# A change to a kernel

A Trainium2 kernel in Tile. Each change is traced through the code before it is run; then its result is given, and at the end why.

## The inputs

From the reference program:

~~~python
D_MODEL = 2048
BATCH = 1
SEQ = 256
DEPTH = 2
HEAD_DIM = 128
ROPE_THETA = 10000.0
BLOCK_Q = 128
EPS = 1e-6
NEG_INF = -1e30
A_HEADS = 8
A_KV_HEADS = 2
IDX_HEADS = 16
IDX_DIM = 128
IDX_TOPK = 256
CONV_CH = 1024
CONV_WIDTH = 31
C_HEADS = 8
N_BRANCH = 3
A_WIDTH = A_HEADS * HEAD_DIM
A_KV_WIDTH = A_KV_HEADS * HEAD_DIM
C_WIDTH = C_HEADS * HEAD_DIM
SPLITS = (A_WIDTH, A_KV_WIDTH, A_KV_WIDTH, A_WIDTH,
          IDX_HEADS * IDX_DIM, IDX_DIM, IDX_HEADS,
          2 * CONV_CH, CONV_CH,
          C_WIDTH, C_WIDTH, C_WIDTH, C_WIDTH,
          N_BRANCH * D_MODEL)
IN_WIDTH = sum(SPLITS)
kernel_name = "hybrid_dsa_conformer_stickbreak_block"
_drawn_inputs = setup_inputs
def setup_inputs(seed: int = 0) -> dict:
    key = jax.random.key(seed)
    ks = jax.random.split(key, 14)
    f32 = jnp.float32
    nrm = lambda k, shape, scale: jax.random.normal(k, shape, f32) * scale
    return {
        "x": nrm(ks[0], (BATCH, SEQ, D_MODEL), 1.0),
        "norm_w": 1.0 + nrm(ks[1], (DEPTH, D_MODEL), 0.02),
        "w_in": nrm(ks[2], (DEPTH, D_MODEL, IN_WIDTH), D_MODEL ** -0.5),
        "conv_w": nrm(ks[3], (DEPTH, CONV_WIDTH, 1, CONV_CH), CONV_WIDTH ** -0.5),
        "conv_b": nrm(ks[4], (DEPTH, CONV_CH), 0.01),
        "conv_ln_w": 1.0 + nrm(ks[5], (DEPTH, CONV_CH), 0.02),
        "conv_ln_b": nrm(ks[6], (DEPTH, CONV_CH), 0.01),
        "w_a_out": nrm(ks[7], (DEPTH, A_WIDTH, D_MODEL), A_WIDTH ** -0.5),
        "w_b_out": nrm(ks[8], (DEPTH, CONV_CH, D_MODEL), CONV_CH ** -0.5),
        "w_c_out": nrm(ks[9], (DEPTH, C_WIDTH, D_MODEL), C_WIDTH ** -0.5),
        "w_out": nrm(ks[10], (DEPTH, D_MODEL, D_MODEL), (2.0 * D_MODEL) ** -0.5),
        "final_norm_w": 1.0 + nrm(ks[11], (D_MODEL,), 0.02),
    }
def setup_inputs(seed=0):
    import zlib
    import numpy as np
    out = dict(_drawn_inputs(seed))
    spreads = {}
    factors = {'norm_w': 4.499, 'conv_b': 8.0, 'conv_ln_w': 8.0, 'conv_ln_b': 8.0, 'final_norm_w': 2.91}
    for name, (base, spread) in spreads.items():
        noise = np.random.default_rng([zlib.crc32(name.encode()), seed]).standard_normal(out[name].shape)
        drawn = base * np.exp(spread * noise) if base else spread * noise
        out[name] = __import__('jax').numpy.asarray(drawn.astype(out[name].dtype))
    for name, factor in factors.items():
        out[name] = (out[name] * factor).astype(out[name].dtype)
    return out
~~~

## The kernel

This version passes the check below. Parts that the changes do not touch are left out, as marked.

~~~python
from contextlib import ExitStack, contextmanager, nullcontext
from functools import partial
import concourse.bass as bass
import concourse.tile as tile
from concourse import mybir
from concourse._compat import with_exitstack
F32 = mybir.dt.float32
F32R = mybir.dt.float32r
AF = mybir.ActivationFunctionType
ALU = mybir.AluOpType
AX = mybir.AxisListType
P = 128
S = 256
NT = S // P
D = 2048
KD = D // P
CW = 1024
KC = CW // P
DEPTH = 2
NH = 8
NIH = 16
TOPK = 64
TAPS = 31
# ... lines 24 to 30 stand in the diff
EPS = 1e-6
NEG = -1e30
TAKEN = -3e38
# ... lines 34 to 38 left out
O_QC, O_KC, O_VC, O_ZC, O_G = 7824, 8848, 9872, 10896, 11920
P_CW, P_CB, P_LW, P_LB, P_END = 0, 248, 256, 264, 272
C_NW, C_ID, C_ONE, C_CB, C_SM, C_UP, C_COS, C_SIN, C_PR = (
# ... lines 42 to 44 left out
def trunk(ctx: ExitStack, tc: tile.TileContext, x, w_in, xt, w_a, w_b, w_c, w_out,
          fnw, consts, out):
    nc = tc.nc
    cp = ctx.enter_context(tc.tile_pool(name="consts", bufs=1))
    wp = ctx.enter_context(tc.tile_pool(name="weights", bufs=1))
    sp = ctx.enter_context(tc.tile_pool(name="slots", bufs=1))
    tp = ctx.enter_context(tc.tile_pool(name="temps", bufs=1))
    dp = ctx.enter_context(tc.tile_pool(name="scratch", bufs=1, space=bass.MemoryType.DRAM))
    ap = ctx.enter_context(tc.tile_pool(name="acc", bufs=2, space=bass.MemoryType.PSUM))
    mp = ctx.enter_context(tc.tile_pool(name="mm", bufs=2, space=bass.MemoryType.PSUM))
# ... lines 55 to 62 left out
    x0n = cp.tile([P, C_ID + S], F32, name="x0n")
    idle = tp.tile([P, P], F32, tag="dg", bufs=1, name="idle")
    nc.vector.memset(idle, 0.0)
    eps = cp.tile([P, 1], F32, name="eps")
    nc.vector.memset(eps, EPS)
# ... lines 68 to 73 stand in the diff
    smask2 = heads(cst[:, C_SM:C_SM + P], 2)
    cos1, sin1 = cst[:, C_COS:C_COS + S], cst[:, C_SIN:C_SIN + S]
    cos2, sin2 = heads(cos1, 2), heads(sin1, 2)
    uid = [0]
    def nm(s):
        uid[0] += 1
        return f"{s}_{uid[0]}"
    def slot(dt=F32):
        return sp.tile([P, KC, S], dt, tag="s8", bufs=13, name=nm("s8"))
    def big():
        return [slot(), slot()]
    def at(b, k):
        return b[k // KC][:, k % KC, :]
    def parts(n):
        return [slot(F32R).rearrange("p (k w) t -> p k w t", w=2) for _ in range(n // 4)]
    class Lazy(list):
        def __init__(self, n, make):
            super().__init__([None] * n)
            self.make = make
# ... lines 93 to 102 left out
    def split_at(b, k, n, src, ts=slice(0, S)):
        split(hi(b, k, n, ts), lo(b, k, n, ts), src)
    def mm_tile():
        return mp.tile([P, 1024], F32, tag="mm", name=nm("mm"))
    def acc_tile():
        return ap.tile([P, 512], F32, tag="acc", bufs=4, name=nm("acc"))
    def t4():
        return tp.tile([P, 1024], F32, tag="t4", bufs=4, name=nm("t4"))
    def ev():
        return tp.tile([P, 512], F32, tag="ev", bufs=3, name=nm("ev"))
    def small(w=16, bufs=8):
        return tp.tile([P, w], F32, tag=f"sm{w}", bufs=bufs, name=nm("sm"))
    waiting = []
# ... lines 116 to 122 left out
    pending = []
# ... lines 124 to 127 left out
    def step_on(e):
        with behind():
            try:
                e[0] = count[0] + next(e[1])
            except StopIteration:
                pending.remove(e)
# ... lines 134 to 150 left out
    def drain(after):
        if hold[0]:
            return
        while waiting and waiting[0][0] <= 0:
            with issue_after(after.ins):
                for f in waiting.pop(0)[1]:
                    f()
            break
        for it in waiting:
            it[0] -= 1
    def flush():
        with issue_after(newest_parts[1].ins):
            while waiting:
                for f in waiting.pop(0)[1]:
# ... lines 165 to 167 left out
    def load_unit(w, k0, kn, segs, dst=None):
        n = sum(c for _, c in segs)
        raw = wp.tile([P, kn, n], F32, tag="raw", bufs=RAWS, name=nm("raw"))
        if dst is None:
            dst = (wp.tile([P, kn, n], F32R, tag=t, bufs=3, name=nm(t)) for t in ("wh", "wl"))
        count[0] += 1
        with tc.high_priority():
            o = 0
            for c0, c in segs:
# ... lines 177 to 180 left out
                else:
                    with queued():
                        dma = nc.sync.dma_start(raw[:, :, o:o + c], src)
# ... lines 184 to 187 left out
                with queued():
                    first[0] = nc.sync.dma_start(cst, consts)
        return (raw, *dst)
# ... lines 191 to 200 stand in the diff
        low(u)
        return u[1:]
    def mult(o, lhsT, rhs, start, stop):
        newest[0] = nc.tensor.matmul(o, lhsT, rhs, start=start, stop=stop, skip_group_check=True)
        return newest[0]
    def chunk_T(w, c0, n, act, nk):
        nf = n // P
        acc = [acc_tile() for _ in range(nf)]
        ku = min(8, 1024 // n)
        for k0 in range(0, nk, ku):
# ... lines 211 to 216 left out
            for k in range(ku):
                for f in range(nf):
                    mm = mult(acc[f][:, :S], wl[:, k, f * P:(f + 1) * P], hi(act, k0 + k)[:, 0, :],
# ... lines 220 to 237 left out
    def turned(srcs, use, later=LATER, tmp=None):
        n = len(srcs)
        if tmp is None:
            tmp = tp.tile([P, n * 512], F32, tag="zt", bufs=1, name=nm("zt"))
        c = srcs[0].shape[1]
        z = away([v.rearrange("p (k e) -> p k e", e=P) for v in srcs], tmp[:, :n * c])
        def rest():
            y = tp.tile([P, n * 512], F32, tag="zy", bufs=1, name=nm("zy"))
            y = y[:, :n * c].rearrange("p (u k i) -> p u k i", u=n * 4, i=32)
            back(z, y)
            yield later - 2
            yield from use(y)
        pending.append([count[0] + 2, rest()])
# ... lines 251 to 254 left out
    def chunk_F(w, c0, act, nk, use, later=LATER):
# ... lines 256 to 267 left out
    def chunk_first(act, units, accs=None, ks=(0, KD)):
        acc = accs or token_accs()
        for k0 in range(*ks, 2):
# ... lines 271 to 274 left out
            for m, (n, (k, w_)) in enumerate(order):
                if between and m == (at or [len(ks)])[0]:
                    between()
                j, i = ((0, 0), (0, 1), (1, 0))[n]
                for t in range(NT):
                    mm = mult(acc[t], part(act, i, k, 1, slice(t * P, (t + 1) * P))[:, 0, :], w_[j],
                              k == 0 and n == 0, k == KD - 1 and n == 2)
            background(mm)
        return acc
    def token_products(accs, n, w_, act, k0, ku, nk, ts):
        for i, j in ((0, 0), (1, 0), (0, 1)):
            for t, acc in zip(ts, accs):
                for k in range(ku):
                    a = part(act, i, k0 + k, 1, slice(t * P, (t + 1) * P))[:, 0, :]
                    mm = mult(acc[:, :n], a, w_[j][:, k, :], k0 + k == 0 and i == 0 and j == 0,
                              k0 + k == nk - 1 and j == 1)
        return mm
    def token_accs():
        return [acc_tile() for _ in range(NT)]
    def wide_accs():
        mm = mm_tile()
        return [mm[:, t * 512:(t + 1) * 512] for t in range(NT)]
    def chunk_N(w, segs, act, nk, ku=2, accs=None, ks=None):
        n = sum(c for _, c in segs)
        if accs is None:
            accs = token_accs()
        for k0 in range(*(ks or (0, nk)), ku):
            background(token_products(accs, n, unit(w, k0, ku, segs), act, k0, ku, nk, range(NT)))
        return accs
    def pieces(n):
        v = tp.tile([P, 512], F32R, tag="ev", bufs=3, name=nm("ev"))
        return v[:, :n], v[:, 256:256 + n]
    class Step:
        def __init__(self, load, mm, cost=1.0, late=False):
            self.load, self.mm, self.cost, self.late = load, mm, cost, late
            self.raw = self.parts = None
            self.events = []
        def at(self, offset, f, early=False):
            self.events.append((offset, early, f))
# ... lines 314 to 321 stand in the diff
        st = Step(lambda: raw_unit(w, k0, c0), None)
        def mm(w_):
            for i, j in ((0, 0), (1, 0), (0, 1)):
                for t, bank in enumerate(banks()):
                    for k in range(2):
                        a = part(act, i, k0 + k, 1, slice(t * P, (t + 1) * P))[:, 0, :]
                        m = mult(bank, a, w_[j][:, k, :], start and i + j + k == 0, stop and j == 1 and k == 1)
            return m
        st.mm = mm
        return st
    def once(make):
        kept = []
        def get():
            if not kept:
                kept.append(make())
            return kept[0]
        return get
    def chunk_steps(w, c0, act, nk, done, banks=None, ks=None, delay=1):
        banks = once(banks or token_accs)
        ks = ks or range(0, nk, 2)
        steps = [plain(w, k0, c0, act, banks, k0 == ks[0], k0 == ks[-1]) for k0 in ks]
# ... lines 343 to 349 stand in the diff
                if n not in banks:
                    banks[n] = acc_tile()
                return banks[n]
# ... lines 353 to 373 stand in the diff
            def product(name, a, k0, t, to, start, load, late=False):
                for h in range(2):
                    def mm(w_, h=h):
                        for i, j in ((0, 0), (1, 0), (0, 1)):
                            for k in range(2):
                                m = mult(bank(to), part(a, i, k0 + h * 2 + k, 1, slice(t * P, (t + 1) * P))[:, 0, :],
                                         w_[j][:, k, :], start and h + i + j + k == 0, False)
                        return m
                    self.steps[name, h] = Step(partial(load, h), mm, 0.5, late)
# ... lines 383 to 411 stand in the diff
        lists = {n: list(v) for n, v in named.items() if isinstance(v, list)}
        out = []
        for word in spec.split():
            n, _, many = word.partition("*")
            if n in lists:
                for _ in range(int(many or 1)):
                    out.append(lists[n].pop(0))
            else:
                g, p = n.split(".")
                out += [named[g][p, h] for h in range(2)] if len(p) == 2 else [named[g][p[:2], "ab".index(p[2])]]
        assert not any(lists.values()), {n: len(v) for n, v in lists.items()}
        return out
    def run(steps, extra=()):
        n = len(steps)
        events = {}
        for i, st in enumerate(steps):
            for off, early, f in st.events:
                events.setdefault((max(i + off, -PARTS), early), []).append(f)
# ... lines 430 to 448 stand in the diff
            mm = steps[s].mm(steps[s].parts[1:])
            for f in events.pop((s, False), ()):
                f()
            background(mm)
        for key in sorted(events):
            for f in events[key]:
                f()
        return [st.parts for st in steps[n:]]
    def rsqrt_mean(ssum, n, buf=None):
        w_ = ssum.shape[-1]
# ... lines 459 to 461 left out
        with tc.high_priority(offset=URGENT):
# ... lines 463 to 472 left out
    def diag_cols(r):
        h, l = pair(S)
        with tc.high_priority(offset=URGENT):
            for t in range(NT):
                ts, rt = slice(t * P, (t + 1) * P), r[:, t:t + 1]
# ... lines 478 to 484 left out
        return tuple(tp.tile([P, n], F32R, tag=t, bufs=1, name=nm(t)) for t in ("ph", "pl"))
# ... lines 486 to 496 left out
    def rope(acc, *dsts):
# ... lines 498 to 500 left out
        with tc.high_priority():
# ... lines 502 to 507 left out
            for dst in dsts:
                two = isinstance(dst, tuple)
# ... lines 510 to 528 left out
    def gate(c0, o, b, w, hx, done=None):
        for k in range(0, KC, 4):
            chunk_F(w, c0 + k * P, hx, KD, partial(gate_use, k, o, b, (lambda k=k: done.count(k // 4) < NT) if done is not None else None),
                    LATER + 2 if k else LATER - 1)
# ... lines 533 to 539 left out
    def x_squares(xc, ssq, q, ts, offset=URGENT):
        n = xc[0].shape[-1]
        sq = ev()
        with tc.high_priority(offset=offset):
            for xt, t in zip(xc, ts):
                nc.scalar.activation(sq[:, :n], xt, AF.Square, accum_out=ssq[:, t, q:q + 1])
    def x_parts_F(xn, k, nw, y):
# ... lines 547 to 553 left out
        with tc.high_priority(offset=URGENT):
            nc.vector.reduce_sum(s, ssq, axis=AX.X)
        return s
    x1 = dp.tile([NT, P, D], F32, name="x1")
    def next_x():
        return Lazy(KD // KC, slot), Lazy(KD // 4, lambda: parts(4)[0])
    xn = next_x()
    def load_x(k, n=2):
        with tc.high_priority(offset=URGENT), queued():
            first[0] = nc.sync.dma_start(xn[0][k // KC][:, k % KC:k % KC + n, :], xt[:, C_ID + k * S:C_ID + (k + n) * S].rearrange("p (k t) -> p k t", t=S))
    with tc.high_priority(offset=URGENT), queued():
        first[0] = nc.sync.dma_start(x0n, xt[:, :C_ID + S])
# ... lines 566 to 573 stand in the diff
        hx = parts(KD)
        xT, ux = xn
        rb = tp.tile([P, S], F32, tag="rb", bufs=1, name=nm("rb"))
        seg = [[(O_UG, 512)], [(O_UA, 512)]]
        with tc.manual_schedule(engines={nc.vector.engine}), ExitStack() as order:
            def scale_x(i):
                k = i * 2
                xs = xT[k // KC][:, k % KC:k % KC + 2, :]
                if layer:
# ... lines 583 to 633 left out
            def next_unit(k0):
                _, wh, wl = ready.pop(0)
# ... lines 636 to 683 left out
            def start_0(k0):
                if k0 == 0:
# ... lines 686 to 695 left out
                    raw, wh, wl = u = loaded.pop(0)
# ... lines 697 to 736 left out
            if layer == 0:
                ga, ua = both = token_accs(), token_accs()
# ... lines 739 to 742 left out
            else:
                order.close()
                ga, ua = both = token_accs(), token_accs()
# ... lines 746 to 789 left out
        def use_i(h, e, y, qi=qi, qi0=qi0, indexed=indexed):
# ... lines 791 to 797 left out
            nc.scalar.copy(s[64:128], e[0:64])
# ... lines 799 to 803 left out
            nc.vector.tensor_add(e[:, :, TOPK:], e[:, :, TOPK:], s[:, :, TOPK:])
            split(*(v[:, h:h + 4, :] for v in qi), e[:, :, TOPK:])
            indexed.append(h)
# ... lines 807 to 814 stand in the diff
            yield from rope_F(kiT, y)
            split(*ki, kiT)
        def key_index_values():
            a = chunk_N(w, [(O_KI, P + NIH), (O_VA, 256)], hx, KD)
            turned([v[:, :P] for v in a], use_ki, LATER - 3)
            for t in range(NT):
                with tc.high_priority():
                    split(va[0][:, t, :], va[1][:, t, :], a[t][:, P + NIH:P + NIH + 256])
# ... lines 823 to 829 left out
        for h in range(0, NIH, 4):
            if h == NIH - 4:
                key_index_values()
            acc = token_accs()
            low_ = mm_tile().rearrange("p (f t) -> p f t", f=4)[:, :, :S - TOPK]
            for k0 in range(0, KD, 2):
                wh, wl = unit(w, k0, 2, [(O_QI + h * P, 512)])
                for k in range(2):
                    kk = k0 + k
                    for i in range(2):
                        mult(acc[0], part(hx, i, kk, 1, slice(P, S))[:, 0, :], wh[:, k, :], kk + i == 0,
                             kk == KD - 1 and i == 1)
                    mult(acc[1], hq[:, kk, :], wh[:, k, :], kk == 0, kk == KD - 1)
                for k in range(2):
                    kk = k0 + k
                    for f in range(4):
                        mm = mult(low_[:, f, :], wl[:, k, f * P:(f + 1) * P], hi(hx, kk)[:, 0, TOPK:],
                                  kk == 0 and f % 2 == 0, kk == KD - 1)
                background(mm)
            e = t4()[:, :4 * (S - TOPK)].rearrange("p (k t) -> p k t", k=4)
# ... lines 850 to 856 stand in the diff
        bias = {}
        def choose(sc, bs, cb, rows):
            for _ in range(TOPK // 8):
                m8 = small(8)[rows, :]
                nc.vector.max(m8, sc)
                nc.vector.match_replace(sc, m8, sc, TAKEN)
            nc.vector.tensor_scalar(bs, sc, -2e38, NEG, op0=ALU.is_gt, op1=ALU.mult)
            nc.vector.tensor_tensor(bs, bs, cb, op=ALU.min)
        def index_first(qi0=qi0, kiT=kiT, wi2=wi2, bias=bias, indexed=indexed):
# ... lines 866 to 873 stand in the diff
                                 start=True, stop=True)
            rl = t4()
            nc.scalar.activation(rl, ps, AF.Relu)
            for i in range(NIH // 2):
                r_ = rl[:, i * P:(i + 1) * P]
                if i == 0:
                    nc.vector.tensor_scalar(sc, r_, wi2[:, :1], None, op0=ALU.mult)
                else:
                    nc.vector.scalar_tensor_tensor(sc, r_, wi2[:, i:i + 1], sc, op0=ALU.mult, op1=ALU.add)
            yield 4
            up = slice(TOPK, P)
            nc.scalar.copy(bs[up, :P], sc[:TOPK, :])
            nc.vector.tensor_add(sc[up, :], sc[up, :], bs[up, :P])
            nc.vector.tensor_add(sc[up, :], sc[up, :], cb[up, :])
            choose(sc[up, :], bs[up, :P], cb[up, :], up)
            nc.vector.tensor_copy(bs[:TOPK, :P], cb[:TOPK, :])
            bias[0] = bs
        def index(qi=qi, ki=ki, wi=wi, bias=bias, indexed=indexed):
# ... lines 892 to 899 stand in the diff
                    hd = g * 4 + q
                    for n, (i, j) in enumerate(((0, 0), (0, 1), (1, 0))):
                        nc.tensor.matmul(ps[:, q * S:(q + 1) * S], qi[i][:, hd, :], ki[j][:, 0, :],
                                         start=n == 0, stop=n == 2)
                rl = t4()
                nc.scalar.activation(rl, ps, AF.Relu)
                for q in range(4):
                    hd = g * 4 + q
                    nc.vector.scalar_tensor_tensor(sc, rl[:, q * S:(q + 1) * S], wi[:, hd:hd + 1],
# ... lines 909 to 922 left out
        qcT = slot()
        def use_q(h, y, qcT=qcT):
# ... lines 925 to 929 left out
        def attend(t, cs, qaT=qaT, roped=roped, kaT=kaT, qk=qk, va=va, bias=bias, attended=attended):
# ... lines 931 to 933 left out
            while True:
                wait = roped.get(cs[-1] * 4, count[0]) + (3 if t else 12) - count[0]
# ... lines 936 to 959 left out
            mx, sm = small(nh), small(nh)
# ... lines 961 to 972 left out
            ph, pl = pair(1024)
# ... lines 974 to 997 left out
        ga = parts(KC)
# ... lines 999 to 1001 left out
        for j in range(2):
            a = chunk_N(w, [(O_VC + j * 512, 512)], hx, KD)
            for t in range(NT):
                with tc.high_priority():
                    nc.scalar.copy(vcr[:, t, j * 512:(j + 1) * 512], a[t])
        finish()
        settle()
        def diag(b):
            return (b[:, :512].rearrange("p (h t) -> p h t", h=2)[:, :, 0:P],
# ... lines 1011 to 1018 stand in the diff
                split(*kp, kcT[:, h0:h0 + 4, 0:P])
            yield 2
            pss = [mm_tile() for _ in range(2)]
            for h in range(4):
                for n, (i, j) in enumerate(((0, 0), (0, 1), (1, 0))):
                    nc.tensor.matmul(pss[h // 2][:, h % 2 * S:(h % 2 + 1) * S], kp[i][:, h, :], qp[j][:, h, :],
# ... lines 1025 to 1029 left out
            for ps in pss:
                nk, lb = t4(), t4()
# ... lines 1032 to 1046 left out
            for nk, lb in pairs:
# ... lines 1048 to 1058 left out
                    nc.tensor.matmul(pc[:, 512:768], upper_r, v[:, 512:768], start=i == 0, stop=i == 1)
                nc.vector.tensor_sub(lb[:, :768], lb[:, :768], pc[:, :768])
                nc.scalar.activation(lb[:, :768], lb[:, :768], AF.Exp)
# ... lines 1062 to 1069 stand in the diff
                for g, (_, lb) in enumerate(pairs):
                    split(*(v[:, g * 512:(g + 1) * 512] for v in wp_), lb[:, :512])
            yield 3
            po = mm_tile()
            for q in range(4):
                for n, (i, j) in enumerate(((0, 0), (0, 1), (1, 0))):
                    nc.tensor.matmul(po[:, q * S:(q + 1) * S], vp[i][:, q * P:(q + 1) * P],
# ... lines 1077 to 1097 left out
        def conv_norm(cv=cv, pr=pr):
            yT = sp.tile([P, KC, S + PAD], F32, tag="yT", bufs=1, name=nm("yT")).rearrange("p k t -> p (k t)")
            red = [yT[:, i * S:(i + 1) * S] for i in range(4)]
            sums = red[2:]
            for i in range(2):
                nc.vector.tensor_reduce(red[i], cv[:, i * 4:i * 4 + 4, :].rearrange("p c t -> p t c"), op=ALU.add, axis=AX.X)
# ... lines 1104 to 1110 stand in the diff
            for i in range(2):
                cs = cv[:, i * 4:i * 4 + 4, :]
                nc.vector.tensor_sub(cs, cs, heads(ps[:, :S], 4))
                sq = t4()
                nc.scalar.activation(sq.rearrange("p (c t) -> p c t", c=4), cs, AF.Square)
                yield 1
                nc.vector.tensor_reduce(sums[i], sq.rearrange("p (c t) -> p t c", c=4), op=ALU.add, axis=AX.X)
# ... lines 1118 to 1124 stand in the diff
            r = rsqrt_mean(ps[:, :S], 1, yT[:, 4 * S:8 * S])
            yield 1
            for i in range(2):
# ... lines 1128 to 1130 left out
                sg = t4()
# ... lines 1132 to 1140 left out
        def mg(j, t, mgs=mgs):
            return mgs[j // 2][:, j % 2, t, :]
        mx = Lazy(KD // 4, lambda: parts(4)[0])
        mf = Lazy(1, slot)
        def use_m(j, y, mx=mx, mf=mf):
# ... lines 1146 to 1149 left out
        def gated(g, sg):
            for t in range(NT):
                nc.scalar.activation(sg[t], g[t], AF.Sigmoid)
        def merge(b, j, y, sg):
            for t in range(NT):
                dst = mg(j, t)
                if b == 0:
                    nc.vector.tensor_mul(dst, y[t], sg[t])
# ... lines 1158 to 1167 stand in the diff
                gated(g, sg)
            if j == 0:
                settle()
# ... lines 1171 to 1176 stand in the diff
            ssq = small(8).rearrange("p (t j) -> p t j", t=NT)
            xfr = Lazy(NT, lambda: slot().rearrange("p a b -> p (a b)"))
            fwl = Lazy(1, lambda: slot().rearrange("p a b -> p (a b)"))
        else:
            ssq = small(8).rearrange("p (t j) -> p t j", t=NT)
            xn = next_x()
        nwn = cst[:, C_NW + (DEPTH - 1) * KD:C_NW + DEPTH * KD]
        def residual(c0, n):
            xc = t4()[:, :NT * n].rearrange("p (t d) -> p t d", t=NT)
# ... lines 1186 to 1190 left out
        def emit_x(xc, accs, q, c0, ts):
            n = xc.shape[-1]
            with tc.high_priority(offset=URGENT):
                for a_, t in zip(accs, ts):
                    nc.vector.tensor_add(xc[:, t, :], a_, xc[:, t, :])
            if last:
                sq = ev()
                for t in ts:
                    with tc.high_priority(offset=URGENT):
                        nc.scalar.activation(sq[:, :n], xc[:, t, :], AF.Square, accum_out=ssq[:, t, q:q + 1])
# ... lines 1201 to 1208 stand in the diff
                nc.scalar.dma_start(x1[:, :, c0:c0 + n].rearrange("t p d -> p t d"), xc)
        def differences(x8, sums, ks):
            h = len(ks)
            (a11, a12), (a21, a22) = ([x8[i][:, :, t * P:(t + 1) * P] for i in range(2)] for t in range(NT))
# ... lines 1213 to 1218 left out
        sums = parts(KC)
        for ks in ((0, 1), (2, 3)):
            x8 = t4().rearrange("p (k t) -> p k t", t=S)
            for i in range(2):
                nc.vector.tensor_add(x8[:, i * 2:i * 2 + 2, :], hi(hx, i * 4 + ks[0], 2).bitcast(F32), lo(hx, i * 4 + ks[0], 2).bitcast(F32))
            differences([x8[:, i * 2:i * 2 + 2, :] for i in range(2)], sums, ks)
        gb = Lazy(KC // 4, lambda: parts(4)[0])
        wc, wb, wo = w_c[layer], w_b[layer], w_out[layer]
        held = {}
        def keep_gate(b, j, g):
            sg = held[b, j] = t4().rearrange("p (t d) -> p t d", t=NT)
            gated(g, [sg[:, t, :] for t in range(NT)])
        def merged(b, j, y):
            sg = held.pop((b, j))
            merge(b, j, y, [sg[:, t, :] for t in range(NT)])
            if b == 1:
                turned([mg(j, t) for t in range(NT)], partial(use_m, j), LATER - 3)
        kept_x, acc3 = {}, once(lambda: [mm_tile()[:, :512] for _ in range(NT)])
        def output(q, banks, k0):
            if last and q == 3:
                return [plain(wo, k, q * 512, mx, acc3, k == 0, False) for k in range(0, KC, 2)]
            def finished():
                xc = kept_x.pop(q)
                emit_x(xc, banks(), q, q * 512, list(range(NT)))
                store_x(xc, q * 512)
            def ask():
                kept_x[q] = residual(q * 512, 512)
            banks = once(banks or wide_accs)
# ... lines 1247 to 1253 stand in the diff
                     for k0 in range(KC, KD, 2)] for i in range(2)]
            for i in range(2):
                rest[i][-1].at(1, lambda i=i: keep_gate(b, j + i, [g.bank(v) for v in ("XY", "ZW")[i]]))
            return g, rest[0], rest[1]
        def products(b, wy, j, gx):
            return chunk_steps(wy, j * 512, gx, KC, partial(merged, b, j), wide_accs)
        def gate_steps(c0, o, b, done):
            out = []
            for k in range(0, KC, 4):
                def use(y, k=k):
                    return gate_use(k, o, b, done, y)
                out += chunk_steps(w, c0 + k * P, hx, KD, lambda a, use=use, k=k: turned(a, use, LATER + 2 if k else LATER - 1))
            return out
        def norm():
            flush()
            start(conv_norm())
        p0 = 0 if last else 2
        osums = Lazy(2, lambda: parts(4)[0])
        def output_sums():
# ... lines 1273 to 1285 stand in the diff
        o = Seven(wo, p0 * 512, mx, osums)
        qs = {}
        for q in range(4):
# ... lines 1289 to 1310 stand in the diff
            extra = [plain(w_in[layer + 1], k0, O_UG, None, None, False, False) for k0 in range(0, 2 * PRE, 2)]
        order = ExitStack()
        pass
        pass
        early_parts = run(steps, extra)
# ... lines 1316 to 1320 left out
        with tc.high_priority(offset=URGENT):
            nc.vector.reduce_sum(known, ssq[:, :, :3], axis=AX.X)
            nc.vector.tensor_scalar(half, known, -0.5 / D, -0.5 * EPS, op0=ALU.mult, op1=ALU.add)
            nc.vector.tensor_scalar(known, known, 1.0 / D, EPS, op0=ALU.mult, op1=ALU.add)
        c0, n = 1536, 512
        xc = residual(c0, n)
        accs = acc3()
        oh, ol = ([slot(F32R).rearrange("p (k a) t -> p k (a t)", a=2) for _ in range(2)] for _ in range(2))
        for k0 in range(0, KC, 2):
            ks = slice(k0 % 4, k0 % 4 + 2)
            unit(w_out[layer], KC + k0, 2, [(c0, n)], dst=(oh[k0 // 4][:, ks, :], ol[k0 // 4][:, ks, :]))
        for t in range(NT):
            m, r, b = (small(1) for _ in range(3))
            kn, hf, ss = known[:, t:t + 1], half[:, t:t + 1], ssq[:, t, 3:4]
            if t < NT - 1:
                for h in range(2):
                    token_products([accs[t]], n, (oh[h], ol[h]), mx, KC + h * 4, 4, KD, [t])
                emit_x(xc, [accs[t]], 3, c0, [t])
            else:
                token_products([accs[t]], n, (oh[0], ol[0]), mx, KC, 4, KD, [t])
                token_products([accs[t]], n, (oh[1], ol[1]), mx, KC + 4, 2, KD - 2, [t])
                with tc.high_priority(offset=URGENT):
                    nc.vector.tensor_add(xc[:, t, :], accs[t], xc[:, t, :])
                sa, kn, hf = (small(1) for _ in range(3))
                sq = ev()
                for j, (pt, s_) in enumerate(((acc_tile(), sa), (acc_tile(), ss))):
                    js = slice(j * 256, (j + 1) * 256)
                    for q, (i, v) in enumerate(((0, oh), (1, oh), (0, ol))):
                        for k in range(2):
                            mult(pt[:, :256], part(mx, i, KD - 2 + k, 1, slice(t * P, (t + 1) * P))[:, 0, :],
                                 v[1][:, 2 + k, js], q == 0 and k == 0, q == 2 and k == 1)
                    with tc.high_priority(offset=URGENT):
# ... lines 1353 to 1418 left out
~~~

## The check

Each version is built for the chip and then run in the instruction-level simulator with its race detector on. The run must end, and the outputs must be finite and agree with the reference within bounds. A version can fail by a data race, a semaphore race, a deadlock, NaN or inf, wrong values, a read of memory that it has not written, or a refusal by the build. The simulator fills memory that was never written with NaN and refuses most reads of bytes that still belong to an earlier tile. Tile gives a tile its slot at its first write; tiles of one tag take their slots in the order in which the code first writes them, while other ready work may be reordered; a deadlock over slots is found when the kernel is built.

## Change 1, to the kernel above

~~~diff
--- before.py
+++ after.py
@@ -24,7 +24,7 @@
 PRE = 2
 RAWS = 5
 PARTS = 2
-LOADS = 4
+LOADS = 5
 LATER = 10
 URGENT = 10 ** 6
 PAD = TAPS - 1
@@ -68,6 +68,10 @@
     ident = cst[:, C_ID:C_ID + P]
     upper = cst[:, C_UP:C_UP + P]
     ones = cst[:, C_ONE:C_ONE + P]
+    ar = cp.tile([P, 2048], F32, name="ar")
+    ar_ka = ar[:, :512].rearrange("p (c t) -> p c t", t=S)
+    ar_ki = ar[:, 512:768].rearrange("p (c t) -> p c t", t=S)
+    ar_sc, ar_bs = ([ar[:, o + i * S:o + (i + 1) * S] for i in range(2)] for o in (768, 1280))
     upper_r, ones_r = (cp.tile([P, P], F32R, name=n) for n in ("upper_r", "ones_r"))
     def heads(a, n):
         return a.unsqueeze(1).to_broadcast([a.shape[0], n, a.shape[-1]])
@@ -191,10 +195,11 @@
     def high(u):
         with tc.high_priority():
             newest_parts[0] = nc.scalar.copy(u[1], u[0])
-    def low(u):
+    def low(u, more=True):
         with tc.high_priority():
             newest_parts[1] = sub = nc.vector.tensor_sub(u[2], u[0], u[1].bitcast(F32))
-        drain(sub)
+        if more:
+            drain(sub)
     def unit(*args, **kw):
         u = load_unit(*args, **kw)
         high(u)
@@ -314,8 +319,16 @@
             return self
     def source(w, k0, kn, c0, n=512):
         return w[k0 * P:(k0 + kn) * P, c0:c0 + n].rearrange("(k p) c -> p k c", p=P)
+    def va_pair():
+        v = sp.tile([P, 2, NT, 2 * P], F32R, tag="va", bufs=1, name=nm("va"))
+        return [v[:, i] for i in range(2)]
+    ring = [0]
     def raw_unit(w, k0, c0):
-        raw = wp.tile([P, 2, 512], F32, tag="raw", bufs=RAWS, name=nm("raw"))
+        ring[0] += 1
+        if ring[0] % (RAWS + 1):
+            raw = wp.tile([P, 2, 512], F32, tag="raw", bufs=RAWS, name=nm("raw"))
+        else:
+            raw = sp.tile([P, 2, 512], F32, tag="va", bufs=1, name=nm("va"))
         nc.sync.dma_start(raw, source(w, k0, 2, c0))
         return raw
     def plain(w, k0, c0, act, banks, start, stop, nk=2):
@@ -343,7 +356,7 @@
         steps[-1].at(delay, lambda: done(banks()))
         return steps
     class Seven:
-        def __init__(self, w, c0, act, sums, added=()):
+        def __init__(self, w, c0, act, sums, added=("P1", "P4")):
             self.banks = banks = {}
             self.steps = {}
             def bank(n):
@@ -353,21 +366,17 @@
             self.bank = bank
             def block(k, n, h):
                 return source(w, k * 4 + h * 2, 2, c0 + n * 512)
-            twos = {}
+            homes = [ar[:, h * 1024:(h + 1) * 1024].rearrange("p (k c) -> p k c", k=2) for h in range(2)]
+            third = {}
             def two(h):
-                g = "pl" if h else "ph"
-                twos[h] = tp.tile([P, 1024], F32, tag=g, bufs=1, name=nm(g)).rearrange("p (k c) -> p k c", k=2)
-                nc.sync.dma_start(twos[h], block(0, 1, h))
+                nc.sync.dma_start(homes[h], block(0, 1, h))
             def more(h, k, n):
-                nc.gpsimd.dma_start(twos[h], block(k, n, h), accum_op=ALU.add)
-            fourth = {}
-            def four(h):
-                fourth[h] = raw_unit(w, 4 + h * 2, c0 + 512)
-            def plus(h):
-                nc.vector.tensor_add(twos[h], twos[h], fourth[h])
-            third = {}
+                nc.gpsimd.dma_start(homes[h], block(k, n, h), accum_op=ALU.add)
+            def plus(h, name):
+                nc.vector.tensor_add(homes[h], homes[h], self.steps[name, h].raw)
             def three(h):
-                third[h] = wp.tile([P, 2, 512], F32, tag="raw", bufs=RAWS, name=nm("raw"))
+                g = ("ph", "pl")[h]
+                third[h] = tp.tile([P, 1024], F32, tag=g, bufs=1, name=nm(g)).rearrange("p (k c) -> p k c", k=2)
                 nc.sync.dma_start(third[h], block(0, 1, h))
             def and_more(h):
                 nc.gpsimd.dma_start(third[h], block(1, 1, h), accum_op=ALU.add)
@@ -383,29 +392,37 @@
             def unit_of(k, n):
                 return lambda h: raw_unit(w, k * 4 + h * 2, c0 + n * 512)
             product("M1", act, 0, 0, "X", True, unit_of(0, 0))
-            product("M5", sums, 4, 1, "W", True, lambda h: twos[h], True)
-            product("M6", sums, 0, 0, "Y", False, lambda h: twos[h], True)
+            product("M5", sums, 4, 1, "W", True, lambda h: homes[h], True)
+            product("M6", sums, 0, 0, "Y", False, lambda h: homes[h], True)
             product("M2", act, 4, 0, "X", False, unit_of(1, 0))
             product("M7", sums, 0, 1, "Y", False, lambda h: third[h], True)
             product("M3", sums, 4, 0, "Z", False, unit_of(1, 1))
-            product("M4", act, 4, 1, "Y", False, lambda h: twos[h], True)
+            product("M4", act, 4, 1, "Y", False, lambda h: homes[h], True)
+            st = self.steps
             for h in range(2):
-                st = self.steps
-                st["M5", h].at(-PARTS - 8, partial(two, h), True)
-                st["M5", h].at(-PARTS - 5, partial(more, h, 0, 0), True)
-                if "M6" in added:
-                    st["M6", h].at(-PARTS - 5, partial(four, h), True)
-                    st["M6", h].at(-PARTS, partial(plus, h), True)
+                st["M5", h].at(-PARTS - 9, partial(two, h), True)
+                if "P1" in added:
+                    st["M1", h].at(-PARTS + 1, partial(plus, h, "M1"), True)
                 else:
-                    st["M5", h].at(-PARTS + 1, partial(more, h, 1, 1), True)
-                st["M6", h].at(-PARTS + 1, partial(more, h, 1, 0), True)
-                st["M7", h].at(-PARTS - 7, partial(three, h), True)
+                    st["M5", h].at(-PARTS - 5, partial(more, h, 0, 0), True)
+                st["M5", h].at(-PARTS + 1, partial(more, h, 1, 1), True)
+                if "P4" in added:
+                    st["M2", h].at(-PARTS + 1, partial(plus, h, "M2"), True)
+                else:
+                    st["M6", h].at(-PARTS + 1, partial(more, h, 1, 0), True)
+                st["M7", h].at(-PARTS - 8, partial(three, h), True)
                 st["M7", h].at(-PARTS - 4, partial(and_more, h), True)
-            st["M1", 1].at(1, lambda: nc.scalar.copy(bank("Y"), bank("X")))
             held = once(ev)
-            st["M5", 1].at(1, lambda: nc.scalar.copy(held(), bank("W")))
-            st["M6", 1].at(1, lambda: nc.vector.tensor_sub(bank("Z"), held(), bank("Y")))
-            st["M7", 1].at(1, lambda: nc.vector.tensor_sub(bank("W"), held(), bank("Y")))
+            def copied(n, get):
+                with tc.high_priority(offset=URGENT):
+                    nc.scalar.copy(get(), bank(n))
+            st["M1", 1].at(0, partial(copied, "X", lambda: bank("Y")))
+            st["M5", 1].at(0, partial(copied, "W", held))
+            def fork(n):
+                with tc.high_priority(offset=URGENT):
+                    nc.vector.tensor_sub(bank(n), held(), bank("Y"))
+            st["M6", 1].at(0, partial(fork, "Z"))
+            st["M7", 1].at(0, partial(fork, "W"))
         def __getitem__(self, key):
             return self.steps[key]
     def gather(spec, **named):
@@ -430,19 +447,19 @@
         steps = [*steps, *extra]
         got = 0
         for s in range(-PARTS, n):
-            for f in events.pop((s, True), ()):
-                f()
             while got < len(steps) and got <= s + PARTS + LOADS:
                 if not steps[got].late:
                     steps[got].raw = steps[got].load()
                 got += 1
+            for f in events.pop((s, True), ()):
+                f()
             if s + PARTS < len(steps):
                 st = steps[s + PARTS]
                 if st.raw is None:
                     st.raw = st.load()
                 st.parts = (st.raw, *(wp.tile([P, 2, 512], F32R, tag=t, bufs=3, name=nm(t)) for t in ("wh", "wl")))
                 high(st.parts)
-                low(st.parts)
+                low(st.parts, st.cost == 1)
             if s < 0:
                 continue
             count[0] += steps[s].cost
@@ -566,8 +583,6 @@
     load_x(1, 1)
     ssq = None
     for layer in range(DEPTH):
-        while len(pending) > 1:
-            step_on(pending[0])
         w = w_in[layer]
         nw = (cst if layer else x0n)[:, C_NW + layer * KD:C_NW + (layer + 1) * KD]
         pr = cst[:, C_PR + layer * P_END:C_PR + (layer + 1) * P_END]
@@ -807,8 +822,8 @@
         hq = slot(F32R).rearrange("p a (b t) -> p (a b) t", t=P)
         for v in range(KD // 4):
             nc.scalar.copy(hq[:, v * 4:v * 4 + 4, :].rearrange("p k (w t) -> p k w t", w=2), hx[v][:, :, :, TOPK:P])
-        kiT = sp.tile([P, 1, S], F32, tag="kiT", bufs=1, name=nm("kiT"))
-        va = [sp.tile([P, NT, 2 * P], F32R, tag=v, bufs=1, name=nm(v)) for v in ("vah", "val")]
+        kiT = ar_ki
+        va = va_pair()
         wi = small(NIH, 2)
         wi2 = tp.tile([P, NIH // 2], F32, tag="wi2", bufs=1, name=nm("wi2"))
         def use_ki(y, ki=ki, kiT=kiT):
@@ -850,7 +865,7 @@
             with tc.high_priority():
                 nc.scalar.copy(e, low_)
             turned(acc, partial(use_i, h, e), LATER + 1 if h < NIH - 4 else LATER - 2)
-        kaT = sp.tile([P, 2, S], F32, tag="kaT", bufs=1, name=nm("kaT"))
+        kaT = ar_ka
         rope(chunk_T(w, O_KA, 256, hx, KD), kaT)
         qk = slot(F32R)
         split(qk[:, 0:2, :], qk[:, 2:4, :], kaT)
@@ -866,8 +881,7 @@
             while len(indexed) < NIH // 4:
                 yield 1
             cb = cst[:, C_CB + P:C_CB + S]
-            sc = tp.tile([P, S], F32, tag="sc", bufs=2, name=nm("sc"))[:, :P]
-            bs = tp.tile([P, S], F32, tag="bias", bufs=2, name=nm("bias"))
+            sc, bs = ar_sc[0][:, :P], ar_bs[0]
             ps = mm_tile()
             for i in range(NIH // 2):
                 nc.tensor.matmul(ps[:, i * P:(i + 1) * P], qi0[:, i * P:(i + 1) * P], kiT[:, 0, :P],
@@ -892,8 +906,7 @@
             while len(indexed) < NIH // 4:
                 yield 1
             cb = cst[:, C_CB:C_CB + S]
-            sc = tp.tile([P, S], F32, tag="sc", bufs=2, name=nm("sc"))
-            bs = tp.tile([P, S], F32, tag="bias", bufs=2, name=nm("bias"))
+            sc, bs = ar_sc[1], ar_bs[1]
             for g in range(NIH // 4):
                 ps = mm_tile()
                 for q in range(4):
@@ -1011,8 +1024,7 @@
                     b[:, 512:768].rearrange("p (h t) -> p h t", h=2))
         stuck = []
         def stick(h0, stuck=stuck, qcT=qcT, kcT=kcT, vcr=vcr, diag=diag):
-            kp = [sp.tile([P, NT, 2 * P], F32R, tag=v, bufs=1, name=nm(v)).rearrange("p a (b t) -> p (a b) t", t=P)
-                  for v in ("vah", "val")]
+            kp = [v.rearrange("p a (b t) -> p (a b) t", t=P) for v in va_pair()]
             qp = [v.rearrange("p (h t) -> p h t", h=4) for v in pair(1024)]
             with behind():
                 split(*qp, qcT[:, h0:h0 + 4, :])
@@ -1062,8 +1074,7 @@
                 for d in diag(lb):
                     nc.vector.tensor_mul(d, d, smask2)
             yield 2
-            vp = [sp.tile([P, NT, 2 * P], F32R, tag=v, bufs=1, name=nm(v)).rearrange("p a b -> p (a b)")
-                  for v in ("vah", "val")]
+            vp = [v.rearrange("p a b -> p (a b)") for v in va_pair()]
             wp_ = pair(1024)
             with behind():
                 split(*vp, vcr[:, 0, h0 * P:(h0 + 4) * P])
@@ -1104,7 +1115,7 @@
                 yield 1
             nc.vector.tensor_add(red[0], red[0], red[1])
             vs = mean_parts(red[0])
-            yield 3
+            yield 8
             ps = mm_tile()
             summed_parts(ps[:, :S], vs)
             yield 1
@@ -1118,7 +1129,7 @@
                 yield 1
             nc.vector.tensor_add(sums[0], sums[0], sums[1])
             vs = mean_parts(sums[0])
-            yield 4
+            yield 8
             ps = mm_tile()
             summed_parts(ps[:, :S], vs)
             yield 1
@@ -1158,10 +1169,7 @@
                 else:
                     nc.vector.tensor_mul(sg[t], y[t], sg[t])
                     nc.vector.tensor_add(dst, dst, sg[t])
-        for j in range(4):
-            if j == 2:
-                gc = parts(KC)
-                gate(O_ZC, qcT, gc, w, hx, stuck)
+        for j in range(2):
             g = chunk_N(w, [(O_G + j * 512, 512)], hx, KD)
             sg = [ev() for _ in range(NT)]
             with tc.high_priority():
@@ -1171,6 +1179,8 @@
             y = chunk_N(w_a[layer], [(j * 512, 512)], ga, KC)
             with tc.high_priority():
                 merge(0, j, y, sg)
+        gc = parts(KC)
+        gate(O_ZC, qcT, gc, w, hx, stuck)
         last = layer == DEPTH - 1
         warm_sqrt()
         if last:
@@ -1201,8 +1211,8 @@
                     nc.vector.tensor_mul(xfr[t][:, c0:c0 + n], xc[:, t, :], fwl[0][:, c0:c0 + n])
             else:
                 x_squares([xc[:, t, :] for t in ts], ssq, q, ts)
-                turned([xc[:, t, :] for t in ts], partial(x_parts_F, xn, c0 // P, nwn), LATER - 2 + (q == 3),
-                       t4() if q == 1 else None)
+                turned([xc[:, t, :] for t in ts], partial(x_parts_F, xn, c0 // P, nwn), LATER - (2, 2, 3, 4)[q],
+                       t4() if q % 2 else None)
         def store_x(xc, c0):
             if not last:
                 n = xc.shape[-1]
@@ -1247,7 +1257,7 @@
             steps = [plain(wo, k, q * 512, mx, banks, k == 0, k == KD - 2) for k in range(k0, KD, 2)]
             steps[-1].at(1, finished).at(-4, ask)
             return steps
-        def gates(b, j, added=()):
+        def gates(b, j, added=("P1", "P4")):
             c0 = O_G + b * D + j * 512
             g = Seven(w, c0, hx, sums, added)
             rest = [[plain(w, k0, c0 + i * 512, hx, lambda i=i: [g.bank(v) for v in ("XY", "ZW")[i]], False, k0 == KD - 2)
@@ -1273,13 +1283,13 @@
             x8 = mf[0]
             for ks in ((0, 1), (2, 3)):
                 differences([x8[:, i * 4 + ks[0]:i * 4 + ks[0] + 2, :] for i in range(2)], osums, ks)
-        g2, c2, d2 = gates(2, 0, ("M6",))
+        g2, c2, d2 = gates(2, 0)
         h2, e2, f2 = gates(2, 2)
         g1, c1, d1 = gates(1, 0)
         h1, e1, f1 = gates(1, 2)
         y2, y1 = ([products(b, wy, j, gx) for j in range(4)] for b, wy, gx in ((2, wc, gc), (1, wb, gb)))
         zb = gate_steps(O_ZB, cv, gb, lambda: bool(stages))
-        zb[0].at(-24, norm)
+        zb[0].at(-16, norm)
         y1[3][0].at(0, output_sums)
         if last:
             y1[3][1].at(0, lambda: nc.sync.dma_start(fwl[0], fnw.partition_broadcast(P)))
@@ -1289,22 +1299,24 @@
             own = q in (p0, p0 + 1)
             banks = (lambda v: lambda: [o.bank(n) for n in v])("ZW" if q - p0 else "XY") if own else None
             qs[q] = output(q, banks, KC if own else 0)
-        rest = "g.M7 g.M3a g.M3b d g.M4a d g.M4b d*2 c*4"
-        woven = "g.M1a y g.M1b y g.M5a y g.M5b y g.M6a y g.M6b y g.M2a y g.M2b y " + rest
-        steps = gather("g.M1 g.M5 g.M6 g.M2 " + rest, g=g2, c=c2, d=d2)
-        steps += gather(woven, g=h2, y=y2[0] + y2[1], c=e2, d=f2)
+        begin = "g.M1a y g.M5a y g.M1b y g.M5b y g.M6a y g.M6b y g.M2a y g.M2b y g.M7a g.M7b "
+        rest = "g.M3a g.M3b d g.M4a d g.M4b c d c d c*2"
+        steps = chunk_steps(w, O_G + 2 * 512, hx, KD, partial(keep_gate, 0, 2)) + products(0, w_a[layer], 2, ga)
+        steps += gather(begin + rest, y=chunk_steps(w, O_G + 3 * 512, hx, KD, partial(keep_gate, 0, 3), wide_accs), g=g2, c=c2, d=d2)
+        steps += products(0, w_a[layer], 3, ga)
+        steps += gather(begin + rest, g=h2, y=y2[0] + y2[1], c=e2, d=f2)
         steps += zb
-        steps += gather(woven, g=g1, y=y2[2] + y2[3], c=c1, d=d1)
-        steps += gather(woven, g=h1, y=y1[0] + y1[1], c=e1, d=f1)
+        steps += gather(begin + rest, g=g1, y=y2[2] + y2[3], c=c1, d=d1)
+        steps += gather(begin + rest, g=h1, y=y1[0] + y1[1], c=e1, d=f1)
         steps += y1[2] + y1[3]
         c, d = 2 - p0, 3 - p0
         if last:
-            steps += qs[c][:6] + gather(
-                "g.M1 g.M5 g.M2 c*2 g.M6 d*4 g.M7 g.M3a g.M3b f g.M4a f g.M4b f*2 e*4",
-                g=o, c=qs[c][6:], d=qs[d], e=qs[p0], f=qs[p0 + 1])
+            steps += qs[c][:4] + qs[d][:2] + gather(
+                "g.M1a d g.M5a d g.M1b c g.M5b c g.M6a c g.M6b c g.M2 g.M7 g.M3a g.M3b f g.M4a f g.M4b f*2 e*4",
+                g=o, c=qs[c][4:], d=qs[d][2:], e=qs[p0], f=qs[p0 + 1])
         else:
             steps += qs[c][:4] + qs[d][:4] + gather(
-                "g.M1a c g.M1b c g.M5a d g.M5b d g.M6a c g.M6b c g.M2a d g.M2b d g.M7 g.M3a g.M3b f g.M4a f g.M4b f*2 e*4",
+                "g.M1a c g.M5a c g.M1b d g.M5b d g.M6a c g.M6b c g.M2a d g.M2b d g.M7 g.M3a g.M3b e g.M4a e g.M4b e*2 f*4",
                 g=o, c=qs[c][4:], d=qs[d][4:], e=qs[p0], f=qs[p0 + 1])
         extra = []
         if not last:
~~~

### Trace

1. The diff, in order.
- `LOADS` 4 to 5: load-ahead in `run`.
- New `ar`, [P, 2048] F32, 8192 bytes, with views for ka, ki, sc and bs.
- `low(u, more)`: may skip `drain`.
- `va_pair` and `raw_unit`: tag "va", bufs 1; every sixth raw tile goes there.
- `Seven`: `homes` replace `twos`, `plus` reads raw tiles, `third` moves to ph/pl, the copies and forks become urgent at offset 0.
- `run`: loads come before early events, and the drain depends on cost.
- The layer-head loop over `pending` is removed.
- kiT, va, kaT, sc, bs, kp and vp are renamed onto `ar` and "va".
- `conv_norm` yields 3 and 4 become 8 and 8.
- Merge chunks j = 2, 3 move into `run`, and the ZC gate follows j = 0, 1.
- `emit_x` delays and tmp change, `norm` moves to -16, and the gather strings are new.

2. Space. Removed: kiT 1024, kaT 2048, sc 2048, bias 2048, vah and val 4096, total 11264 bytes. Added: ar 8192 and va 4096, total 12288. Growth is 1024 bytes per partition. The widths of `cst` and some tiles are left out, so no full total can be formed. A raw tile is 2 x 512 x 4 = 4096 bytes, and `va_pair` is 2 x 2 x 256 x 4 = 4096, so the tag does not grow.

3. Views. `ar[:, 512:768]` with t=256 gives [P, 1, 256], as `kiT[:, 0, :P]` needs. `ar_ka` is [P, 2, 256]. sc takes 768 to 1279 and bs 1280 to 1791, two of 256 each, so `index_first` and `index` do not overlap. Each home is 1024 columns as [P, 2, 512], matching `block`. Shapes close.

4. Gather positions, `begin + rest`: M1a 0, M5a 2, M1b 4, M5b 6, M6a 8, M6b 10, M2a 12, M2b 14, M7a 16, M7b 17, M3 18 and 19, d 20, M4a 21, d 22, M4b 23, c 24, d 25, c 26, d 27, c 28 and 29. Letter counts are y 8, c 4, d 4. The y lists are 8 (`nk`=16) or 4+4. The assert on emptied lists holds.

5. Does each home hold the right sum? `two` is at M5-11: iterations -9 and -5. `plus` M1 is at -1 and 3, adding block(0,0). M5 is split at iterations 0 and 4, afterwards. `more(h,1,1)` comes at 1 and 5; M6 is split at 6 and 8. `plus` M2 comes at 11 and 13 with `unit_of(1, 0)`; M4 is split at 19 and 21. The sequence is B01, +B00, +B11, +B10, the same as the old one. The Trainium skill's DMA page warns that an accumulating DMA must wait for earlier accesses of the same bytes; here all go through one Tile tile, whose overlapping accesses Tile orders with semaphores.

6. Can the next group load a home too early? The next `two(0)` falls at 30-9 = 21, after M4a's split at 19. `two(1)` is at 25, after M4b's split at 21. The first group starts at step 12 of `run` (8 gate steps, 4 product steps), so its first `two` is at iteration 3 and nothing is clamped to -2. The margin is two iterations for home 0, and it closes.

7. The output groups. In the last layer c = qs[2][4:] has 4 and d = qs[3][2:] has 2 (qs[3] holds only 4 steps); the string has four c and two d. M2a 12, M2b 13, M7a 14, M4a 19. `plus` M2b is at 12, M4b is split at 19. In layer 0 c and d have 4 each and the string uses 4 and 4. e now enters X and Y before M4a: additions commute, and the fork reading Y at M7b (17) precedes the first e (20). Closed.

8. PSUM. Y is seeded by `nc.scalar.copy` and then accumulated with start False. The Trainium skill's PSUM page says such a matmul adds only where the written bit is set. First-use order is now X, W, Y, Z. The acc users just before it that are printed write all 512 columns (`token_products` with n = 512, `plain`), leaving bits set; the 400-column key chunk is followed by 512-column chunks. The accumulators inside `chunk_F` are left out. The y streams use `wide_accs`, hence tag "mm", so the four acc banks stay with `Seven`. X is copied after M1b and M2 arrives at 12; program order protects it.

9. Raw ring. At iteration s loads reach step s+7, and splits are at s+2. `plus` M1 reads its raw at M1-1. The tile that later takes its slot has its DMA wait for the vector add. The add needs only `two(h)`, issued at M1a-9 or M1a-5, ahead on the sync queue. No cycle.

10. Could "va" close a cycle with `stick`? A `stick` alive inside `run` could want va while a raw tile holds it. That raw tile is freed by its split, which needs wh/wl slots freed by older matmuls. A cycle could close if those matmuls open an "mm" tile behind `stick`'s own. `settle()` runs at j == 0, before `run`; its body and the lines starting `stick` are left out. The printed lines show no such cycle, but this stays open.

11. ph/pl: `three` at M7-10 is 6 and 7, `and_more` at 10 and 11, splits at 14 and 15. `third` for h2 is released 15 steps before zb; norm starts at -16, and its first product is later. g1's `third` starts 22 steps after zb begins. No printed allocation blocks it.

12. Drains. Half-cost steps no longer drain but still add 0.5 to `count`. From a `merged` at position 8 of h1, a delay of 7 counts covers the y steps 11, 13 and 15: three drains where ten happened. If `away` or `back` queue more than that in `waiting`, `use` would be emitted before its data. Those bodies are left out. The widened `conv_norm` yields (8 and 8) fit the slower drain.

13. Removed pending loop. At the end of layer 0, e (q=2) finishes at 26 and f (q=3) at 30. q=3 has delay LATER-4 = 6 counts, and x columns k = 12 to 15 are first needed by unit 12/2 = 6; q=2 has 7 counts, 3 already spent, and needs unit 4. The numbers fit the new order. The layer-1 reader lines are left out, so how far ahead `scale_x` runs is unseen.

14. t4: (0,2) is held for iterations 8 to 12, (0,3) from 28 to 46, (2,0) and (2,1) from 40 and 42. That is three of 4 at most, and later two.

15. Weighing. No printed line gives a failure. The riskiest new access is `two(0)` over home 0, closed by M4a's split at 19 against 21. The open risks are delayed reads (steps 12, 13), then a slot deadlock (step 10). The forecast is a pass.

Verdict before the run: it passes the check (chance of passing: 64 in 100).

### Result

The version deadlocked.

~~~text
DeadlockException: Deadlock detected!
Tile mm_2959_16311 (needed by I-16314, InstMatmult from kernel.py::209) is waiting for a slot of tag 'mm' of pool 'mm' (bufs=2); all of that tag's slots are held by mm_2942_16221, mm_2958_16310.
Tile va_2996_16503 (needed by I-16504, InstDMACopy from kernel.py::332) is waiting for a slot of tag 'va' of pool 'slots' (bufs=1); all of that tag's slots are held by va_2962_16341.
Tile wh_2963_16343 (needed by I-16345, InstTensorCopy from kernel.py::197) is waiting for a slot of tag 'wh' of pool 'weights' (bufs=3); all of that tag's slots are held by wh_2948_16265, wh_2951_16283, wh_2960_16325.
Tile raw_2980_16420 (needed by I-16421, InstDMACopy from kernel.py::332) is waiting for a slot of tag 'raw' of pool 'weights' (bufs=5); all of that tag's slots are held by raw_2947_16263, raw_2950_16281, raw_2955_16304, raw_2968_16371, raw_2975_16404.
If the tiles on a line above must be live at the same time, raise bufs= for their tag or give some of them another tag.
  line 1427, in kernel: with tile.TileContext(nc) as tc:
~~~

## Trying a fix

`mm_2959`, needed by `mult`, finds both mm slots held by `mm_2942` and `mm_2958`. The consecutive pair 2958/2959 fits `acc3`, which makes two mm tiles for `qs[3]`; `mm_2942` fits the one `wide_accs` tile of `qs[2]`. The old last-layer order finished all eight c steps before any d step. The change runs `qs[c][:4] + qs[d][:2]` and puts c's last four after all d steps, so three tiles must live in `bufs=2`. The blocked d steps fit `wh_2948`, `wh_2951` and `wh_2960`; `wh_2963` then fits M5a, and the raw and va waits follow behind it. The repair must hold both streams in two slots. Each `acc3` tile uses only 512 of 1024 columns, so one `wide_accs` tile suffices. Moving c earlier would instead bring its reads of the last `mx` columns closer to `merged`.

~~~diff
--- before.py
+++ after.py
@@ -1244,5 +1244,5 @@
             if b == 1:
                 turned([mg(j, t) for t in range(NT)], partial(use_m, j), LATER - 3)
-        kept_x, acc3 = {}, once(lambda: [mm_tile()[:, :512] for _ in range(NT)])
+        kept_x, acc3 = {}, once(wide_accs)
         def output(q, banks, k0):
             if last and q == 3:
~~~

c and d now need one mm tile each, two in all, as the layer 0 output streams already do. The halves are 2048 bytes, one PSUM bank each, so start flags and shapes stay as they were, and the tail indexes `accs[t]` unchanged. PSUM use falls by one slot. What remains is what the deadlock may have hidden: delayed `turned` reads under fewer drains, or a race at the reused homes. A pass is likelier than not. Chance of passing: 75 in 100.

The patched version passed the check.

The run confirms the cause and the patch: the program built and matched the reference. It cures the fault and keeps the change's order; it gives up only separate release of the two halves. The pool keeps its two slots; what falls by one is the number of tiles that must be live at once, from three to two. Reading the waits as particular steps rests partly on left-out lines. The patched version was not run on a chip.

## Why change 1 failed

The deciding rule comes from the message and from `bufs=2`: every tile of a tag that must be live at once needs its own slot, and an accumulator stays live from its first product to its last read. Before the change, program order protected these lines, since `c*2` stood before `d*4`. Nothing else limited how many "mm" tiles `qs[2]` and `acc3` kept open.

On a chip. The build stops while the instructions are being ordered, so no program exists and nothing reaches a chip.

The trace in hindsight. Step 7 went wrong. For the streams `c` and `d` it matched the number of steps to the letters of the string, but never asked which PSUM tiles those steps open and keep. Step 8 set "mm" aside after the y streams, and no step counted it for `qs[2]` beside `acc3`.

Step 10 looked for an "mm" cycle only through `stick`. `va` does appear in the message, but nothing there shows `stick` to be involved.

Step 6's load at 21 is right for g1 to h1, which are adjacent. From g2 to h2 four product steps lie between, giving 25.

Step 12 also miscounted: the ten iterations 9 to 18 split steps 11 to 20, and the full-cost ones are y at 11, 13 and 15 and d at 20, so four drains remain, not three. Its doubt about the short delay did not come true: the patched version keeps `LATER - 3` and passes.

Step 14 swaps two gates. The `d` steps end at 39 and the `c` steps at 41, so (2,1) is held from 40 and (2,0) from 42; its count of three tiles is unaffected.

Step 15 says that no printed line gives a failure. The two `mm_tile()` calls of `acc3`, the one of `wide_accs`, the new order, `bufs=2` and the `bufs=3` of `wh` and `wl` are all printed, and together they give it.

To carry over. When a change interleaves two accumulation streams that ran one after the other, count the tiles of each PSUM tag that both keep open from first write to last read, following each bank getter to its number of tile calls, and compare the sum with `bufs`.
